# A change to a kernel

A Trainium2 kernel in raw Bass. Each change is traced through the code before it is run; then its result is given, and at the end why.

## The inputs

From the reference program:

~~~python
D_MODEL = 1024
BATCH = 1
SEQ = 256
DEPTH = 2
GRID_W = 64
CTX_LEN = 256
Q_BLOCK = 128
ROPE_BASE = 10000.0
NORM_EPS = 1e-6
H_A = 8
N_A = 64
RW = H_A * N_A
DECAY_LORA = 64
ICLR_LORA = 64
GATE_LORA = 128
GN_EPS = 64e-5
RWKV_COLS = 3 * RW + 2 * DECAY_LORA + 2 * ICLR_LORA + GATE_LORA
H_B = 4
DIFF_HD = 64
DIFF_QK = H_B * 2 * DIFF_HD
DIFF_V = H_B * 2 * DIFF_HD
DIFF_COLS = 2 * DIFF_QK + DIFF_V
H_C = 8
Q_LORA = 384
KV_LORA = 256
MLA_NOPE = 64
MLA_ROPE = 32
MLA_V = 64
MLA_COLS = Q_LORA + KV_LORA + MLA_ROPE
N_BRANCH = 3
BRANCH_W = RW
GATE_COLS = N_BRANCH * D_MODEL
N_IN = RWKV_COLS + DIFF_COLS + MLA_COLS + GATE_COLS
D_FF = -(-8 * D_MODEL // (3 * 256)) * 256
kernel_name = 'hybrid_rwkv7_diffattn_mla_prefix_dit_block'
~~~

The reference program's inputs, by name, type and shape:

~~~text
x: float32 [1, 256, 1024]
c: float32 [1, 1024]
ctx: float32 [1, 256, 1024]
c_ctx: float32 [1024]
ada_w: float32 [2, 1024, 6144]
ada_b: float32 [2, 6144]
norm1_g: float32 [2, 1024]
norm2_g: float32 [2, 1024]
w_in: float32 [2, 1024, 7200]
rwkv_shift_mu: float32 [2, 2, 1920]
rwkv_w0: float32 [2, 2, 512]
rwkv_w2: float32 [2, 2, 64, 512]
rwkv_a0: float32 [2, 2, 512]
rwkv_a2: float32 [2, 2, 64, 512]
rwkv_g2: float32 [2, 128, 512]
rwkv_k_k: float32 [2, 512]
rwkv_k_a: float32 [2, 512]
rwkv_r_k: float32 [2, 8, 64]
rwkv_ln_w: float32 [2, 512]
rwkv_ln_b: float32 [2, 512]
diff_lambda: float32 [2, 4, 64]
diff_subln_g: float32 [2, 128]
mla_q_norm_g: float32 [2, 384]
mla_kv_norm_g: float32 [2, 256]
mla_w_uq: float32 [2, 384, 768]
mla_w_uk: float32 [2, 256, 512]
mla_w_uv: float32 [2, 256, 512]
w_branch: float32 [2, 3, 512, 1024]
w_out: float32 [2, 1024, 1024]
ffn_w_gate: float32 [2, 1024, 2816]
ffn_w_up: float32 [2, 1024, 2816]
ffn_w_down: float32 [2, 2816, 1024]
final_norm_g: float32 [1024]
~~~

## The kernel

This version passes the check below. Parts that the changes do not touch are left out, as marked.

~~~python
import math
from contextlib import ExitStack
import numpy as np
import concourse.bass as bass
from concourse import mybir
F32 = mybir.dt.float32
F32R = mybir.dt.float32r
ALU = mybir.AluOpType
ACT = mybir.ActivationFunctionType
AX = mybir.AxisListType
P = 128
DEPTH, D, KT = 2, 1024, 8
T, HALF = 512, 256
C = 64
NCH = T // C
RW, RT = 512, 4
W_COLS = 7200
A0, B0, C0, G0 = 0, 1920, 1920 + 1536, 1920 + 1536 + 672
DFF, FT = 2816, 22
EPS = 1e-6
GN_EPS = 64e-5
# ... lines 22 to 28 stand in the diff
MLA_SCALE = 96 ** -0.5
IDENT, MASK, ONES, BONES, PERM, PERM32, COSB, SINB, COSC, SINC, INSIDE = (
    0, 128, 256, 384, 512, 640, 768, 1024, 1280, 1536, 1792)
NTAB = INSIDE + NCH * (C + 1)
MU, N1, N2, W0, A0C, KKC, KAC, RKC, LNW, LNB, SUBG, QNG, KVG, NPAR = (
# ... lines 34 to 63 left out
class Plan:
# ... lines 65 to 69 left out
    def mark(self, name, *key, by=1):
        self.count[name] = self.count.get(name, 0) + by
        self.at[(name, *key)] = self.count[name]
        return self.sem_of(name), by
    def dma(self, name, *key):
        return self.mark(name, *key, by=16)
    def when(self, name, *key):
        return self.sem_of(name), (self.known.at[(name, *key)] if self.known else 1)
    def job(self, *key):
        n = len(self.jobs)
        self.jobs[key] = n
        return n
# ... lines 82 to 90 left out
        key = self.known.release[n] if self.known else ("x",)
        return self.when(*key[1:]) if key[0] == "mark" else self.full(*key)
    def half_read(self, m):
        key = self.known.read[m] if self.known else ("x",)
# ... lines 95 to 97 left out
def weight_chunks(w, l):
# ... lines 99 to 104 left out
    if l == 0:
        yield from ada(0, 0)
# ... lines 107 to 127 left out
    for d in range(4):
        yield from attention_branches(d)
    if l == DEPTH - 1:
        for d in range(8):
            yield from rwkv_gate(d)
    for d in range(4, 8):
        yield from attention_branches(d)
    yield from ada(l, 1)
    yield from ada(l, 2)
    if l + 1 < DEPTH:
        yield from ada(l + 1, 0)
        for d in range(4):
            yield from rwkv_gate(d)
    for d in range(8):
        yield from rwkv_branch(d)
        if l < DEPTH - 1 and d + 4 < 8:
            yield from rwkv_gate(d + 4)
    for j in range(4):
        yield ("O", j), 8, 256, [(0, 256, 0, 8, cols(w["w_out"][l], 256 * j, 256))]
# ... lines 147 to 153 left out
def split_halves(l):
    def left_right(name, slots):
        for half in range(2):
            yield name, half, (0, 8), (P * half, P * half + P), slots
    early, gates, late = ("early", 3), ("early", 2), ("late", 4)
    for j in range(4):
        yield from left_right(("B", j), early)
# ... lines 161 to 163 left out
    yield from left_right(("C", 0), early)
    yield from left_right(("C", 1), early)
    yield ("C", 2), 0, (0, 8), (0, P), early
    yield ("C", 2), 1, (0, 8), (P, P + 96), early
    for j in range(7):
        yield from left_right(("A", j), early)
    yield ("A", 7), 0, (0, 8), (0, P), early
    for d in range(4):
        yield from left_right(("G12", d), gates)
    if l == DEPTH - 1:
        for d in range(8):
            yield ("G0", d), 0, (0, 8), (0, P), gates
    for d in range(4, 8):
        yield from left_right(("G12", d), gates)
# ... lines 178 to 183 stand in the diff
                yield (name, j), half, (0, 8), (P * half, P * half + P), late
    for d in range(4):
        for kc, nk in enumerate((8, 8, 6)):
            for half in range(2):
                yield ("FD", d, kc), half, (0, nk), (P * half, P * half + P), late
# ... lines 189 to 192 left out
def build(nc, w, tab, out, plan, ctx):
# ... lines 194 to 199 left out
    mark, dma, when, full, drained, drain = plan.mark, plan.dma, plan.when, plan.full, plan.drained, plan.drain
# ... lines 201 to 210 left out
    ring = sb("ring", [P, NW, WSLOT])
# ... lines 212 to 215 left out
    csil = sb("csil", [P, KT, 2])
    mods_all = sb("mods", [P, DEPTH, 48, 2])
    gsc_all = sb("gsc", [P, DEPTH, 2, KT, 2])
# ... lines 219 to 237 left out
    def rounded(name, kb, shape):
        return nc.alloc_sbuf_tensor_at(name, [P, *shape], F32R, offset=arena_at + int(1024 * kb))
    w_lo = nc.alloc_sbuf_tensor_at("w_lo", [P, NW, WSLOT], F32R, offset=ring_at)
    w_hi = {"early": rounded("w_hi_early", 124.25, [3, KT * P]), "late": rounded("w_hi_late", 136, [4, KT * P])}
# ... lines 242 to 247 stand in the diff
    def f_hi(k, toks):
        return f_hi_a[:, k, toks] if k < 12 else f_hi_b[:, k - 12, toks]
    H = view(0, [KT, T])
    X = view(16, [KT, T])
    M = view(32, [KT, T])
# ... lines 253 to 268 left out
    TOKS = view(48, [4, KT * P])
    TOK = view(146, [KT * P])
# ... lines 271 to 289 left out
    NB = view(136.25, [C, C])
    NT = view(112, [C * C // 4])
    NTP = view(108.25, [(C - CSPLIT) * C])
# ... lines 293 to 301 left out
    X2 = view(56, [KT, T])
# ... lines 303 to 306 left out
    m12_dram = dram("m12_spill", [P, KT, T])
    xdram = dram("x_spill", [P, KT * T])
# ... lines 309 to 324 left out
    chunk_at, split_at = {}, {}
# ... lines 326 to 330 left out
    split_list = [(l, *item) for l in range(DEPTH) for item in split_halves(l)]
    hi_slot, hi_before, last_in, turn = {}, {}, {}, {}
    for m, (l, name, half, _, _, (slots, count)) in enumerate(split_list):
        split_at[(l, name, half)] = m
# ... lines 335 to 338 left out
    def half_views(m, ring_tensor):
        l, name, half, (k0, k1), (c0, c1), _ = split_list[m]
        n = chunk_at[(l, name)]
        _, nk, nn, _ = chunk_list[n]
        slot = ring_tensor[:, n % NW, 0:nk * nn].rearrange("p (k n) -> p k n", n=nn)
# ... lines 344 to 349 stand in the diff
            groups[4:4] = [("G0", d) for d in range(0, 8, 2)]
        first = split_at[(l, ("G12", 0), 0)]
        return groups, first
    block = ctx.enter_context(nc.Block())
    @block.sync
    def _(sp):
# ... lines 356 to 365 left out
        for l in range(DEPTH):
# ... lines 367 to 371 left out
            for name, nk, nn, parts in weight_chunks(w, l):
                if n >= NW:
                    sp.wait_ge(*plan.released(n - NW))
                slot = ring[:, n % NW, 0:nk * nn].rearrange("p (k n) -> p k n", n=nn)
# ... lines 376 to 387 left out
    def _(pool):
# ... lines 389 to 391 left out
        for l in range(DEPTH):
            for key in [("fd", l - 1, k) for k in range(KT)] if l else [("xin", i, h) for i in range(4) for h in range(2)]:
# ... lines 394 to 401 left out
                rows = slice(HALF * h, HALF * h + HALF)
                src = v_dram[rows, :].rearrange("t (h v) -> h t v", h=8)[:, ::-1, :]
                pool.dma_start(vr_dram[rows, :].rearrange("t (h v) -> h t v", h=8), src).then_inc(*dma("v_reversed", l))
            for i in range(8):
                pool.wait_ge(*when("bk", l, i))
# ... lines 407 to 412 stand in the diff
                pool.wait_ge(*when(f"b_spilled{i % 2}", l, i))
            pool.wait_ge(*when("v_reversed", l))
            def chunk_early(c):
                b = c % 2
                name = f"chunk_in{b}"
                pool.dma_start(cA[:, b], a_dram[c]).then_inc(*dma(name, l, c))
                pool.dma_start(cB[:, b], b_dram[c]).then_inc(*dma(name, l, c))
                pool.dma_start(cV[C:P, b, 0], v_dram[C * c:C * c + C, :]).then_inc(*dma(name, l, c))
                pool.dma_start(cV[C:P, b, 1], vr_dram[C * c:C * c + C, :]).then_inc(*dma(name, l, c))
            for c in range(2):
                chunk_early(c)
# ... lines 424 to 430 stand in the diff
                if 2 <= s < CSPLIT:
                    pool.wait_ge(*when("inverse_col", l, s))
                nc.gpsimd.tensor_tensor(tmp, NB[:, 0:s, s:s + 1].broadcast_to([P, s, n]), NB[:, s:s + 1, t0:C].broadcast_to([P, s, n]), ALU.mult).then_inc(*mark("inverse_term", l, s))
                pool.wait_ge(*when("inverse_term", l, s))
                nc.gpsimd.tensor_tensor(NB[:, 0:s, t0:C], NB[:, 0:s, t0:C], tmp, ALU.add).then_inc(*mark("inverse_right", l, s))
                pool.wait_ge(*when("inverse_right", l, s))
            pool.wait_ge(*when("inverted", l))
            pool.dma_start(i_dram.rearrange("u s t -> u (s t)"), NB.rearrange("p s t -> p (s t)")).then_inc(*dma("inverse_out", l))
# ... lines 439 to 463 left out
    def _(pe):
        chunk_no = [0]
        chunk_of = {}
        def job(*key):
            n = plan.job(*key)
            if n >= NBANK:
                pe.wait_ge(sem_of(f"psum_drained{n % NBANK}"), n // NBANK)
            return PS[n % NBANK]
# ... lines 472 to 474 left out
        def weights(l, *name):
            n = chunk_no[0]
            chunk_no[0] += 1
            got, nk, nn, _ = chunk_list[n]
            assert got == name, (got, name)
            pe.wait_ge(*when(f"weights_in{n % NW}", n))
            chunk_of[name] = n
            return ring[:, n % NW, 0:nk * nn].rearrange("p (k n) -> p k n", n=nn)
        def release(name, *key):
            plan.release[chunk_of[name]] = key
        def sum_rows(key, tiles, lhs, toks, sq=SQ):
            ps = job(*key)
# ... lines 487 to 493 left out
        def project(key, wt, c0, m, rhs, nk, ps_rows=slice(0, P), n=T, ready=None):
            ps = job(*key)
            for k in range(nk):
                if ready:
                    pe.wait_ge(*ready(k))
                mm = pe.matmul(ps[ps_rows, 0:n], wt[:, k, c0:c0 + m], rhs(k), start=(k == 0), stop=(k == nk - 1))
            mm.then_inc(*done(*key))
# ... lines 501 to 506 left out
                plan.read[m] = ("mark", "half_read", m)
        def project_split(key, l, name, half, x_hi, x_lo, n, first=0, last=None, ready=None, rows=slice(0, P)):
            m = split_at[(l, name, half)]
            lo, hi, _ = half_views(m, w_lo)
# ... lines 511 to 517 stand in the diff
                pe.matmul(ps, hi[:, k, :], x_hi(first + k), start=(first + k == 0), stop=False, skip_group_check=True)
                pe.matmul(ps, hi[:, k, :], x_lo(first + k), start=False, stop=False, skip_group_check=True)
                mm = pe.matmul(ps, lo[:, k, :], x_hi(first + k), start=False, stop=(first + k == last - 1), skip_group_check=True)
            half_is_read(m, mm, *(key if first + nk == last else ()))
        def project_h(key, l, name, half, toks, **more):
            job(*key)
            project_split(key, l, name, half, lambda k: h_hi[:, k, toks], lambda k: h_lo[:, k, toks], toks.stop - toks.start, **more)
        pe.wait_ge(*when("tables"))
        for i in range(4):
            pe.wait_ge(*when(f"tok{i}"))
            for h in range(2):
                ps = job("xin", i, h)
# ... lines 530 to 532 left out
        def modulation(l, part):
            for j in range(8 * part, 8 * part + 8):
                wt = weights(l, "ada", l, j)
                ps = job("ada", l, j)
                for k in range(KT):
                    mm = pe.matmul(ps[0:2, 0:256], csil[:, k, :], wt[:, k, :], start=(k == 0), stop=(k == KT - 1))
                mm.then_inc(*done("ada", l, j))
                release(("ada", l, j), "ada", l, j)
        def modulation_columns(l, part):
            pe.wait_ge(*when(f"mods_in_{l}_{part}"))
            ps = job("modt", l, part)
            pe.transpose(ps[:, 0:32], mrow[:, part, :], cst[0:32, IDENT:IDENT + 32]).then_inc(*done("modt", l, part))
        for l in range(DEPTH):
            pe.wait_ge(*when(f"prow2_{l}"))
            ps = job("par2", l)
# ... lines 548 to 550 left out
        for l in range(DEPTH):
            pe.wait_ge(*when(f"prow_{l}"))
            ps = job("par", l)
            pe.transpose(ps[:, 0:NPAR], prow[0:NPAR, l, 0, :], cst[0:NPAR, IDENT:IDENT + NPAR]).then_inc(*done("par", l))
        modulation_columns(0, 0)
        for l in range(DEPTH):
            o = outs(l)
            no = o.stop - o.start
            sum_rows(("n1", l), KT, ones, slice(0, T), SQH)
            for j in range(4):
                weights(l, "B", j)
                for jj in range(2):
                    b = 2 * j + jj
                    tk = o if b < 4 else slice(0, T)
                    project_h(("qk", l, b), l, ("B", j), jj, tk, ready=(lambda k: when("h1", l, k)) if b == 0 else None)
                    if b >= 1:
                        pe.wait_ge(*drained("qk", l, b - 1))
                        ps = job("qkrot", l, b - 1)
                        pe.matmul(ps[:, 0:HALF], cst[:, PERM:PERM + P], QK[:, b - 1, LAT], start=True, stop=True).then_inc(*done("qkrot", l, b - 1))
                release(("B", j), "qk", l, 2 * j + 1)
            for j in range(2):
                weights(l, "B", 4 + j)
                pss = [job("vd", l, j, t) for t in range(4)]
# ... lines 574 to 580 stand in the diff
                            kk = 4 * half + k
                            pe.matmul(pss[t][:, 0:256], h_hi[:, kk, tt], hi[:, k, :], start=(kk == 0), stop=False, skip_group_check=True)
                            pe.matmul(pss[t][:, 0:256], h_lo[:, kk, tt], hi[:, k, :], start=False, stop=False, skip_group_check=True)
                            mm = pe.matmul(pss[t][:, 0:256], h_hi[:, kk, tt], lo[:, k, :], start=False, stop=(kk == KT - 1), skip_group_check=True)
                        if half and t < 3:
# ... lines 586 to 589 left out
            ps = job("qkrot", l, 7)
            pe.matmul(ps[:, 0:HALF], cst[:, PERM:PERM + P], QK[:, 7, LAT], start=True, stop=True).then_inc(*done("qkrot", l, 7))
            for b in range(6):
                if b % 2 == 0:
                    weights(l, "C", b // 2)
# ... lines 595 to 600 left out
            ps = job("krot", l)
# ... lines 602 to 604 left out
            for j in range(2):
                wt = weights(l, "uq", j)
                for hh in range(4):
                    h = 4 * j + hh
                    project(("mq", l, h), wt, 96 * hh, 96, lambda k: ZC[:, k, o], 3, ps_rows=slice(0, 96), n=no)
                    if h >= 1:
                        pe.wait_ge(*drained("mq", l, h - 1))
                        ps = job("mqrot", l, h - 1)
# ... lines 613 to 616 left out
            wt = weights(l, "uk")
            for j in range(4):
                project(("mk", l, j), wt, P * j, P, lambda k: ZC[:, 3 + k, :], 2)
            release(("uk",), "mk", l, 3)
            wt = weights(l, "uv")
            for t in range(4):
                ps = job("mv", l, t)
                for k in range(2):
                    mm = pe.matmul(ps[:, :], ZC[:, 3 + k, P * t:P * t + P], wt[:, k, :], start=(k == 0), stop=(k == 1))
# ... lines 626 to 628 left out
            ps = job("mqrot", l, 7)
            pe.matmul(ps[64:96, 0:HALF], cst[64:96, PERM32:PERM32 + 32], MQ[64:96, 7, LAT], start=True, stop=True).then_inc(*done("mqrot", l, 7))
            units = attention_units(l)
            def scores(i):
                kind, h, q, nk = units[i]
                qs = slice(P * q, P * q + P)
                if kind == "diff":
# ... lines 636 to 638 left out
                    for c in range(2):
                        ps = job("sc", l, i, c)
                        pe.matmul(ps[:, 0:P * nk], QK[64 * c:64 * c + 64, h, qs], QK[64 * c:64 * c + 64, 4 + h, 0:P * nk],
                                  start=True, stop=True).then_inc(*done("sc", l, i, c))
                else:
# ... lines 644 to 649 left out
                    ps = job("sc", l, i, 0)
                    pe.matmul(ps[:, 0:P * nk], MQ[0:96, h, qs], MK[0:96, h, 0:P * nk], start=True, stop=True).then_inc(*done("sc", l, i, 0))
            def transposed(i):
                kind, h, q, nk = units[i]
                pe.wait_ge(*when("probs", l, i))
                ps = job("pt", l, i)
# ... lines 656 to 706 left out
            def branch12(d):
# ... lines 708 to 711 left out
                wt = weights(l, "W12", d)
# ... lines 713 to 770 left out
            for p in range(4):
                pe.wait_ge(*when("rkk", l, p))
                ps = job("bonus", l, p)
                pe.matmul(ps[:, 0:no], bones, BV[:, p, o], start=True, stop=True).then_inc(*done("bonus", l, p))
# ... lines 775 to 783 left out
            for c in range(NCH):
                b = c % 2
                pe.wait_ge(*when(f"chunk_in{b}", l, c))
                for g in range(2):
                    ps = job("U", l, c, g)
# ... lines 789 to 798 left out
                for g in range(2):
                    ps = job("SA", l, c, g)
# ... lines 801 to 808 left out
                for g in range(2):
                    pe.wait_ge(*drained("SA", l, c, g))
                    if yjobs:
                        ps = job("Y", l, c, g)
# ... lines 813 to 820 left out
                    ps = job("S", l, c, g)
# ... lines 822 to 831 left out
            for p in range(4):
                pe.wait_ge(*when("ysum", l, p))
                ps = job("gmean", l, p)
                pe.matmul(ps[:, 0:no], bones, Y[:, 0, p, o], start=True, stop=True).then_inc(*done("gmean", l, p))
            if l < DEPTH - 1:
                gate0(0)
            for p in range(4):
                pe.wait_ge(*when("ysq", l, p))
                ps = job("gvar", l, p)
                pe.matmul(ps[:, 0:no], bones, RO[0][:, p, o], start=True, stop=True).then_inc(*done("gvar", l, p))
# ... lines 842 to 844 left out
            for p in range(4):
                ps = job("lora_g", l, p)
                pe.matmul(ps[:, 0:no], lora[:, 2, P * p:P * p + P], ZS[:, 14, o], start=True, stop=True).then_inc(*done("lora_g", l, p))
            if l < DEPTH - 1:
                gate0(3)
            for d in range(8):
                wt = weights(l, "W0", d)
                if d == 0:
                    for p in range(4):
                        pe.wait_ge(*drained("lora_g", l, p))
                ps = job("w0", l, d)
                for k in range(4):
                    mm = pe.matmul(ps[:, 0:no], wt[:, k, :], YA[:, k, o], start=(k == 0), stop=(k == 3))
                mm.then_inc(*done("w0", l, d))
# ... lines 859 to 870 stand in the diff
                weights(l, "FG", j)
                weights(l, "FU", j)
                for jj in range(2):
                    for key, name in ((("fg", l, 2 * j + jj), "FG"), (("fu", l, 2 * j + jj), "FU")):
                        project_h(key, l, (name, j), jj, o, ready=(lambda k: when("h2", l, k)) if key[2] == 0 and name == "FG" else None)
                release(("FG", j), "fg", l, 2 * j + 1)
                release(("FU", j), "fu", l, 2 * j + 1)
            for dp in range(4):
                for jj in range(2):
                    job("fd", l, 2 * dp + jj)
                for kc, (k0, k1) in enumerate(((0, 8), (8, 16), (16, 22))):
                    weights(l, "FD", dp, kc)
                    for jj in range(2):
                        project_split(("fd", l, 2 * dp + jj), l, ("FD", dp, kc), jj, lambda k: f_hi(k, o), lambda k: f_lo[:, k, o], no,
                                      first=k0, last=FT, ready=(lambda k: when("ffn_hidden", l, k)) if dp == 0 and jj == 0 else None)
                    plan.release[chunk_of[("FD", dp, kc)]] = plan.read[split_at[(l, ("FD", dp, kc), 1)]]
        sum_rows(("nf",), KT, ones, LAT, SQH)
        for k in range(KT):
            pe.wait_ge(*when("final", k))
        for i in range(2):
            for h in range(2):
                ps = job("xout", i, h)
# ... lines 893 to 896 left out
    def _(act):
        A = nc.scalar.activation
        def step(ins):
            ins.then_inc(*mark("act_step", plan.count.get("act_step", 0)))
            act.wait_ge(sem_of("act_step"), plan.count["act_step"])
        def weights_rounded(m):
            raw, hi, n = half_views(m, ring)
            act.wait_ge(*when(f"weights_in{n % NW}", n))
            if hi_before[m] is not None:
                act.wait_ge(*plan.half_read(hi_before[m]))
            A(hi, raw, ACT.Copy).then_inc(*mark("w_hi", m))
        def squares(key, src, tiles, toks, sq=SQ):
# ... lines 909 to 919 left out
        for i in range(4):
            for h in range(2):
                act.wait_ge(*full("xin", i, h))
                A(X[:, 4 * h:4 * h + 4, P * i:P * i + P], bank("xin", i, h)[:, :].rearrange("p (k t) -> p k t", k=4), ACT.Copy).then_inc(*drain("xin", i, h))
        rows_before = [None]
        def modulation(l, part):
            for h in range(2):
# ... lines 927 to 929 left out
                for j in js:
# ... lines 931 to 933 left out
                    A(AROWF[0:2, h, 256 * (j % 4):256 * (j % 4) + 256], bank("ada", l, j)[0:2, 0:256], ACT.Copy).then_inc(*drain("ada", l, j))
# ... lines 935 to 938 left out
        def modulation_back(l, part):
            for h in range(2):
                act.wait_ge(*when(f"mods_out{h}", l, part))
            act.dma_start(mrow[:, part, :], m_dram[l, part].rearrange("s (j n) -> (s j) n", n=P)).then_inc(*dma(f"mods_in_{l}_{part}"))
        for l in range(DEPTH):
            act.wait_ge(*full("par2", l))
            A(par2[:, l, :], bank("par2", l)[:, 0:NPAR2], ACT.Copy).then_inc(*drain("par2", l))
# ... lines 946 to 950 left out
        for l in range(DEPTH):
            act.wait_ge(*full("par", l))
            A(par[:, l, :], bank("par", l)[:, 0:NPAR], ACT.Copy).then_inc(*drain("par", l))
# ... lines 954 to 957 left out
        for l in range(DEPTH):
            mods = mods_all[:, l]
            o = outs(l)
            no = o.stop - o.start
# ... lines 962 to 974 left out
            for b in range(8):
                tk = o if b < 4 else slice(0, T)
                act.wait_ge(*full("qk", l, b))
                A(QK[:, b, tk], bank("qk", l, b)[:, 0:tk.stop - tk.start], ACT.Copy).then_inc(*drain("qk", l, b))
                weights_rounded(b0 + b + 3)
            for j in range(2):
# ... lines 981 to 983 left out
                for t in range(4):
                    act.wait_ge(*full("vd", l, j, t))
                    A(VD[:, t, 256 * j:256 * j + 256], bank("vd", l, j, t)[:, 0:256], ACT.Copy).then_inc(*drain("vd", l, j, t))
            weights_rounded(b0 + 14)
            for b in range(6):
# ... lines 989 to 991 left out
                A(ZC[rows, b, tk], bank("zc", l, b)[rows, 0:tk.stop - tk.start], ACT.Copy).then_inc(*drain("zc", l, b))
# ... lines 993 to 1000 left out
            for h in range(8):
                act.wait_ge(*full("mq", l, h))
                A(MQ[0:96, h, o], bank("mq", l, h)[0:96, 0:no], ACT.Copy).then_inc(*drain("mq", l, h))
# ... lines 1004 to 1008 left out
            for t in range(4):
                act.wait_ge(*full("mv", l, t))
                A(MV[:, t, :], bank("mv", l, t)[:, :], ACT.Copy).then_inc(*drain("mv", l, t))
# ... lines 1012 to 1021 left out
            def evacuate(i):
# ... lines 1023 to 1026 left out
                A(PT[:, i % 2, 0:P * nk], bank("pt", l, i)[:, 0:P * nk], ACT.Copy).then_inc(*drain("pt", l, i))
            def attended(i):
# ... lines 1029 to 1031 left out
                if kind == "diff":
                    A(YB[:, h, qs], bank("av", l, i)[:, 0:P], ACT.Copy).then_inc(*drain("av", l, i))
                else:
                    r = slice(64 * (h % 2), 64 * (h % 2) + 64)
                    A(YC[r, h // 2, qs], bank("av", l, i)[r, 0:P], ACT.Copy).then_inc(*drain("av", l, i))
# ... lines 1037 to 1052 left out
            for b in range(15):
                lo = l == 1 and (b < 4 or b == 14)
# ... lines 1055 to 1058 left out
                A(ZS[:, b, tk], bank("za", l, b)[:, 0:tk.stop - tk.start], ACT.Copy, scale=mu0[:, b:b + 1]).then_inc(*mark("zs_own", l, b))
# ... lines 1060 to 1078 left out
            groups, gate_half = gate_groups(l)
# ... lines 1080 to 1084 left out
            for c in range(NCH):
# ... lines 1086 to 1088 left out
                A(VT[0:C, c % 4, :], bank("vtok", l, c)[0:C, :], ACT.Copy).then_inc(*drain("vtok", l, c))
# ... lines 1090 to 1111 left out
            def turned(i):
                for g in range(2):
# ... lines 1114 to 1116 left out
                    A(BKT[:, i % 2, 4 * g:4 * g + 4, :], bank("bkt", l, i, g)[:, :].rearrange("p (c n) -> p c n", c=4), ACT.Copy).then_inc(*drain("bkt", l, i, g))
            def gate12(d):
                for g in range(2):
# ... lines 1120 to 1122 left out
                    A(GS[:, g, 0:no], bank("g12", l, d, g)[:, 0:no], ACT.Sigmoid).then_inc(*drain("g12", l, d, g))
# ... lines 1124 to 1134 left out
            def merged12_out(d):
                act.wait_ge(*when("m12", l, d))
                act.dma_start(m12_dram[:, d, 0:no], GS[:, 0, 0:no]).then_inc(*dma("m12_out", l, d))
            def beside_scores(j):
# ... lines 1139 to 1141 left out
                elif l == DEPTH - 1 and j < 8:
                    for d in (2 * j - 8, 2 * j - 7):
                        act.wait_ge(*full("g0", l, d))
                        A(M[:, d, 0:no], bank("g0", l, d)[:, 0:no], ACT.Sigmoid).then_inc(*drain("g0", l, d))
# ... lines 1146 to 1165 left out
            for c in range(NCH):
                act.dma_start(NB[16 * c:16 * c + 16], a_dram[c, 0:C, :, 0:C].rearrange("s u t -> u s t")).then_inc(*dma("nb_in", l))
# ... lines 1168 to 1173 left out
            act.dma_start(M[:, :, o], m12_dram[:, :, 0:no]).then_inc(*dma("m12_back", l))
# ... lines 1175 to 1182 left out
            for c in range(NCH):
                for g in range(2):
# ... lines 1185 to 1187 left out
                    A(R[0:C, 4 * g:4 * g + 4, :], bank("U", l, c, g)[0:C, :].rearrange("p (i n) -> p i n", i=4), ACT.Copy).then_inc(*drain("U", l, c, g))
                if not (l and c < 4):
                    for g in range(2):
# ... lines 1191 to 1195 left out
                        A(dst, bank("Y", l, c, g)[:, 0:4 * C].rearrange("p (i t) -> p i t", i=4), ACT.Copy).then_inc(*drain("Y", l, c, g))
            def gate0(d):
                if l < DEPTH - 1:
                    act.wait_ge(*full("g0", l, d))
                    if d >= 4:
                        act.wait_ge(*when("merged", l, d - 4))
                    A(GATE[:, d % 4, 0:no], bank("g0", l, d)[:, 0:no], ACT.Sigmoid).then_inc(*drain("g0", l, d))
            if l < DEPTH - 1:
                for g in range(2):
                    act.wait_ge(*full("S", l, NCH - 1, g))
                for d in range(4):
                    weights_rounded(split_at[(l, ("G0", d), 0)])
            for p in range(4):
                act.wait_ge(*drained("gmean", l, p))
                A(RO[0][:, p, o], Y[:, 0, p, o], ACT.Square).then_inc(*mark("ysq", l, p))
            gate0(0)
            for p in range(4):
                act.wait_ge(*drained("gvar", l, p))
                A(RO[1][:, p, o], RO[1][:, p, o], ACT.Sqrt).then_inc(*mark("groot", l, p))
            for d in range(1, 8):
# ... lines 1216 to 1221 stand in the diff
            for k in range(KT):
                act.wait_ge(*drained("wo", l, k))
            squares(("n2", l), lambda k: X2[:, k, o], KT, o, SQH)
            root(("n2", l), o)
            for k in range(KT):
# ... lines 1227 to 1230 left out
            for f in range(FT):
                act.wait_ge(*full("fg", l, f))
                A(f_raw[:, f, o], bank("fg", l, f)[:, 0:no], ACT.Sigmoid).then_inc(*mark("fsg", l, f))
                if f:
                    act.wait_ge(*drained("fu", l, f - 1))
                    A(f_hi(f - 1, o), f_raw[:, f - 1, o], ACT.Copy).then_inc(*mark("f_hi", l, f - 1))
                weights_rounded(m0 + 2 * f + 4)
                weights_rounded(m0 + 2 * f + 1 + 4)
            act.wait_ge(*drained("fu", l, FT - 1))
            A(f_hi(FT - 1, o), f_raw[:, FT - 1, o], ACT.Copy).then_inc(*mark("f_hi", l, FT - 1))
            for m in range(m0 + 2 * FT + 4, m0 + 2 * FT + 24):
                weights_rounded(m)
        for k in range(KT):
            act.wait_ge(*drained("fd", DEPTH - 1, k))
        squares(("nf",), lambda k: X[:, k, LAT], KT, LAT, SQH)
        root(("nf",), LAT)
        for i in range(2):
            for h in range(2):
# ... lines 1249 to 1251 left out
                A(TOK[:, 512 * h:512 * h + 512], bank("xout", i, h)[:, :], ACT.Copy).then_inc(*drain("xout", i, h))
    @block.vector
    def _(dve):
        V = nc.vector
        def step(ins):
            ins.then_inc(*mark("dve_step", plan.count.get("dve_step", 0)))
            dve.wait_ge(sem_of("dve_step"), plan.count["dve_step"])
        def weights_rest(m):
# ... lines 1260 to 1266 stand in the diff
            V.tensor_scalar(RS[:, toks], ps[:, 0:toks.stop - toks.start], 1.0 / n, EPS, ALU.mult, ALU.add).then_inc(*drain(*key))
            dve.wait_ge(*when("root", *key))
            step(V.reciprocal(RS[:, toks], RS[:, toks]))
        def modulation_columns(l, part):
# ... lines 1271 to 1273 left out
            V.tensor_tensor(mods[:, js, :], bank("modt", l, part)[:, 0:32].rearrange("p (s j) -> p j s", s=2),
                            par2[:, l, ADAB + 16 * part:ADAB + 16 * part + 16].unsqueeze(2).broadcast_to([P, 16, 2]), ALU.add).then_inc(*drain("modt", l, part))
            if part != 1:
                n, sc, g = (0, 8, N1) if part == 0 else (1, 32, N2)
                dve.wait_ge(*drained("modt", l, part))
                step(V.scalar_tensor_tensor(gsc_all[:, l, n], mods[:, sc:sc + 8, :], 1.0,
                                            par[:, l, g:g + 8].unsqueeze(2).broadcast_to([P, 8, 2]), ALU.add, ALU.mult))
# ... lines 1281 to 1283 left out
        for l in range(DEPTH):
            lam, lamv = lam_all[:, l], lamv_all[:, l]
            dve.wait_ge(*when(f"lamv_{l}"))
            for j in range(2):
                step(V.tensor_tensor(lamv[:, 128 * j:128 * j + 64], lamv[:, 128 * j:128 * j + 64], lamv[:, 128 * j + 64:128 * j + 128], ALU.mult))
# ... lines 1289 to 1293 left out
        for l in range(DEPTH):
            o = outs(l)
            no = o.stop - o.start
# ... lines 1297 to 1299 left out
            step(V.tensor_tensor(lam[:, 2:3], lam[:, 0:1], lam[:, 1:2], ALU.subtract))
            step(V.tensor_scalar(lam[:, 2:3], lam[:, 2:3], lam_init, None, ALU.add))
            V.tensor_scalar(subg[:, :], pcol[:, SUBG:SUBG + 1], 1.0 - lam_init, None, ALU.mult)
            step(V.tensor_tensor(mu0[:, :], pcol[:, MU:MU + 15], pcol[:, MU + 15:MU + 30], ALU.add))
            V.tensor_scalar(mu0[:, :], mu0[:, :], -1.0, 1.0, ALU.mult, ALU.add).then_inc(*mark("mu0", l))
            step(V.tensor_scalar(kaneg[:, :], pcol[:, KAC:KAC + 4], -1.0, 1.0, ALU.mult, ALU.add))
            b0 = split_at[(l, ("B", 0), 0)]
            for m in range(3):
                weights_rest(b0 + m)
            mean_square(("n1", l), D, slice(0, T))
            dve.wait_ge(*when("x_spilled", l))
            def modulated(name, x, n, shift, halves):
                def rest(k):
                    for s in halves:
                        tk = slice(HALF * s, HALF * s + HALF)
                        dve.wait_ge(*when(f"{name}_hi", l, k, s))
                        V.scalar_tensor_tensor(h_lo[:, k, tk], h_raw[:, k, tk], mods[:, shift + k, s:s + 1],
                                               h_hi[:, k, tk].bitcast(F32), ALU.add, ALU.subtract).then_inc(*mark(name, l, k))
                for k in range(KT):
# ... lines 1319 to 1324 left out
                rest(KT - 1)
            modulated("h1", X, 0, 0, (0, 1))
            def rope(raw, x, cosc, sinc, rows, name, key, n):
                dve.wait_ge(*full(*raw))
                r = ROT[rows, n % 2, :]
                V.tensor_tensor(r, bank(*raw)[rows, 0:HALF], cst[rows, sinc:sinc + HALF], ALU.mult).then_inc(*drain(*raw))
                step(V.tensor_tensor(x, x, cst[rows, cosc:cosc + HALF], ALU.mult))
                dve.wait_ge(*drained(*raw))
                V.tensor_tensor(x, x, r, ALU.add).then_inc(*mark(name, *key))
            allp = slice(0, P)
            q32 = slice(64, 96)
            weights_rest(b0 + 3)
            for b in range(8):
                weights_rest(b0 + b + 4)
                if b == 7:
                    weights_rest(b0 + 12)
                    weights_rest(b0 + 13)
                rope(("qkrot", l, b), QK[:, b, LAT], COSB, SINB, allp, "qk_ready", (l, b), b)
            for m in range(14, 18):
                weights_rest(b0 + m)
# ... lines 1345 to 1354 left out
            V.tensor_copy(MK[q32, :, :], ZC[q32, 5:6, :].broadcast_to([32, 8, T])).then_inc(*mark("mk_rope", l))
# ... lines 1356 to 1365 left out
            def normalised(i):
# ... lines 1367 to 1372 left out
                if kind == "diff":
                    step(V.tensor_scalar(PR[:, i % 3, 1, 0:n], PR[:, i % 3, 1, 0:n], rsum[:, 1, i:i + 1], lam[:, 2:3], ALU.mult, ALU.mult))
                    V.scalar_tensor_tensor(PR[:, i % 3, 0, 0:n], PR[:, i % 3, 0, 0:n], rsum[:, 0, i:i + 1], PR[:, i % 3, 1, 0:n],
                                           ALU.mult, ALU.subtract).then_inc(*mark("probs", l, i))
# ... lines 1377 to 1386 left out
            for b in range(15):
                lo = l == 1 and (b < 4 or b == 14)
# ... lines 1389 to 1395 left out
                V.scalar_tensor_tensor(s[:, :, 0:HALF - 1], z[:, :, 1:HALF], pcol[:, MU + 15 + b:MU + 16 + b], s[:, :, 0:HALF - 1],
                                       ALU.mult, ALU.add).then_inc(*drain("za", l, b))
# ... lines 1398 to 1408 left out
                if b - 2 in KK_AT:
                    p = KK_AT.index(b - 2)
                    dve.wait_ge(*drained("kkn", l, p))
                    step(V.tensor_scalar(RK[:, p, :], RK[:, p, :], 1e-12, None, ALU.max))
                    step(V.reciprocal(RK[:, p, :], RK[:, p, :]))
                    V.tensor_tensor(KK[:, p, :], KK[:, p, :], RK[:, p, :], ALU.mult).then_inc(*mark("kk", l, p))
            groups, gate_half = gate_groups(l)
            def gates_rest(i):
                if i < len(groups):
                    for half in range(2):
                        weights_rest(gate_half + 2 * i + half)
            gates_rest(0)
# ... lines 1421 to 1423 left out
            def scaled(i):
# ... lines 1425 to 1431 left out
                V.tensor_tensor_scan(E65, cst[:, INSIDE:INSIDE + NCH * (C + 1)], W65, 0.0, ALU.mult, ALU.add).then_inc(*mark("scanned", l, i))
# ... lines 1433 to 1435 left out
                step(V.tensor_scalar(TA, AI, pcol[:, KAC + p:KAC + p + 1], kaneg[:, p:p + 1], ALU.mult, ALU.add))
                step(V.tensor_tensor(TA, TA, k, ALU.mult))
# ... lines 1438 to 1440 left out
                else:
                    step(V.scalar_tensor_tensor(GT[:, o], TA[:, o], pcol[:, RKC + p:RKC + p + 1], r[:, o], ALU.mult, ALU.mult))
                    V.tensor_tensor(BV[:, p, o], BV[:, p, o], GT[:, o], ALU.add).then_inc(*mark("rkk", l, p))
# ... lines 1444 to 1447 left out
                for h in range(2):
# ... lines 1449 to 1452 left out
                    else:
                        ins = V.tensor_tensor(ar[:, cs, C:P], directed(r, d)[:, h], e[:, cs, 1:C + 1], ALU.mult)
                ins.then_inc(*mark("ar", l, i))
            def scaled_back(i):
# ... lines 1457 to 1465 left out
                for h in range(2):
                    cs = slice(4 * h, 4 * h + 4)
                    V.tensor_tensor(BK[:, cs, 0:C], directed(TB, d)[:, h], r3[:, cs, :], ALU.mult)
                    ins = V.tensor_tensor(BK[:, cs, C:P], directed(TA, d)[:, h], r3[:, cs, :], ALU.mult)
                ins.then_inc(*mark("bk", l, i))
            def masked(i):
                for g in range(4):
# ... lines 1473 to 1475 left out
                    V.tensor_tensor(AS[:, g], bank("A", l, i, g)[:, :].rearrange("p (c n) -> p c n", c=4),
                                    cst[:, MASK:MASK + P].unsqueeze(1).broadcast_to([P, 4, P]), ALU.mult).then_inc(*drain("A", l, i, g))
            def merged12(d):
                for g in range(2):
                    dve.wait_ge(*full("w12", l, d, g))
                    dve.wait_ge(*drained("g12", l, d, g))
                    V.tensor_tensor(GS[:, g, 0:no], bank("w12", l, d, g)[:, 0:no], GS[:, g, 0:no], ALU.mult).then_inc(*drain("w12", l, d, g))
                for g in range(2):
                    dve.wait_ge(*drained("w12", l, d, g))
                V.tensor_tensor(GS[:, 0, 0:no], GS[:, 0, 0:no], GS[:, 1, 0:no], ALU.add).then_inc(*mark("m12", l, d))
            scaled(0)
            scaled_back(0)
# ... lines 1488 to 1495 stand in the diff
                    scaled_back(i + 1)
                masked(i)
            for p in range(4):
                dve.wait_ge(*full("bonus", l, p))
                V.tensor_tensor(BV[:, p, o], bank("bonus", l, p)[:, 0:no], ZS[:, 8 + p, o], ALU.mult).then_inc(*drain("bonus", l, p))
            pieces = (("weights", 5), ("merge", 4), ("weights", 6), ("merge", 5), ("weights", 7), ("merge", 6), ("merge", 7))
            at = (0, 0, 10, 14, 21, 25, 35) if l == 0 else (0, 0, 0, 0, 4, 8, 13)
            def beside_inverse(s):
                for (kind, d), when_due in zip(pieces, at):
                    if when_due == s and kind == "weights":
                        gates_rest(d + (4 if l == DEPTH - 1 else 0))
# ... lines 1507 to 1512 left out
            for s in range(1, CSPLIT - 1):
                n = CSPLIT - 1 - s
                tmp = NT[:, 0:s * n].rearrange("p (j t) -> p j t", t=n)
                step(V.tensor_tensor(tmp, NB[:, 0:s, s:s + 1].broadcast_to([P, s, n]), NB[:, s:s + 1, s + 1:CSPLIT].broadcast_to([P, s, n]), ALU.mult))
# ... lines 1517 to 1523 stand in the diff
            for c in range(NCH):
                b = c % 2
                for g in range(2):
                    dve.wait_ge(*full("SA", l, c, g))
                    dve.wait_ge(*when(f"chunk_in{b}", l, c))
                    V.tensor_copy(cV[0:C, b, g, :], bank("SA", l, c, g)[0:C, :]).then_inc(*drain("SA", l, c, g))
                for g in range(2):
# ... lines 1531 to 1534 left out
                    for ii in range(4):
                        i = 4 * g + ii
                        for hh in range(2):
                            r = slice(C * hh, C * hh + C)
                            ins = V.scalar_tensor_tensor(S[r, i, r], S[r, i, r], dend[r, i, c:c + 1],
                                                         ps[r, P * ii + C * hh:P * ii + C * hh + C], ALU.mult, ALU.add)
# ... lines 1541 to 1545 left out
            for p in range(4):
# ... lines 1547 to 1549 left out
                V.tensor_tensor(Y[:, 0, p, o], Y[:, 0, p, o], Y[:, 1, p, o], ALU.add).then_inc(*mark("ysum", l, p))
            if l < DEPTH - 1:
                for d in range(4):
                    weights_rest(split_at[(l, ("G0", d), 0)])
            for p in range(4):
                dve.wait_ge(*full("gmean", l, p))
                V.scalar_tensor_tensor(Y[:, 0, p, o], bank("gmean", l, p)[:, 0:no], -1.0 / 64, Y[:, 0, p, o], ALU.mult, ALU.add).then_inc(*drain("gmean", l, p))
            for p in range(4):
                dve.wait_ge(*full("gvar", l, p))
                V.tensor_scalar(RO[1][:, p, o], bank("gvar", l, p)[:, 0:no], 1.0 / 64, GN_EPS, ALU.mult, ALU.add).then_inc(*drain("gvar", l, p))
            for p in range(4):
                dve.wait_ge(*when("groot", l, p))
                step(V.reciprocal(RO[1][:, p, o], RO[1][:, p, o]))
                step(V.scalar_tensor_tensor(Y[:, 0, p, o], Y[:, 0, p, o], pcol[:, LNW + p:LNW + p + 1], RO[1][:, p, o], ALU.mult, ALU.mult))
# ... lines 1564 to 1569 stand in the diff
                    weights_rest(split_at[(l, ("G0", d + 4), 0)])
                dve.wait_ge(*full("w0", l, d))
                dve.wait_ge(*drained("g0", l, d))
                gate = GATE[:, d % 4, 0:no] if l < DEPTH - 1 else M[:, d, 0:no]
# ... lines 1574 to 1579 stand in the diff
                for s in sides(l):
                    tk = slice(HALF * s, HALF * s + HALF)
# ... lines 1582 to 1587 stand in the diff
            mean_square(("n2", l), D, o)
            modulated("h2", X2, 1, 24, sides(l))
            def hidden_rest(f):
                dve.wait_ge(*when("f_hi", l, f))
                V.tensor_tensor(f_lo[:, f, o], f_raw[:, f, o], f_hi(f, o).bitcast(F32), ALU.subtract).then_inc(*mark("ffn_hidden", l, f))
            for f in range(FT):
                dve.wait_ge(*when("fsg", l, f))
                V.tensor_tensor(f_raw[:, f, o], bank("fg", l, f)[:, 0:no], f_raw[:, f, o], ALU.mult).then_inc(*drain("fg", l, f))
                weights_rest(m0 + 2 * f + 4)
# ... lines 1597 to 1600 left out
                V.tensor_tensor(f_raw[:, f, o], bank("fu", l, f)[:, 0:no], f_raw[:, f, o], ALU.mult).then_inc(*drain("fu", l, f))
                weights_rest(m0 + 2 * f + 1 + 4)
            hidden_rest(FT - 1)
            for k in range(KT):
                if k % 2 == 0:
                    m1 = m0 + 2 * FT + 4 + 3 * k
                    for m in range(m1, min(m1 + 6, m0 + 2 * FT + 24)):
                        weights_rest(m)
                dve.wait_ge(*full("fd", l, k))
                for s in sides(l):
                    tk = slice(HALF * s, HALF * s + HALF)
                    ins = V.scalar_tensor_tensor(X[:, k, tk], bank("fd", l, k)[:, tk.start - o.start:tk.stop - o.start],
                                                 mods[:, 40 + k, s:s + 1], X2[:, k, tk], ALU.mult, ALU.add)
                ins.then_inc(*drain("fd", l, k))
        mean_square(("nf",), D, LAT)
        for k in range(KT):
# ... lines 1617 to 1621 left out
def program(new_bass, shapes):
    plan = None
    for _ in range(2):
# ... lines 1625 to 1632 left out
def kernel(**inputs):
    import concourse.bacc as bacc
    from concourse.bass_utils import run_bass_kernel_spmd
# ... lines 1636 to 1640 left out
~~~

## The check

Each version is built for the chip and then run in the instruction-level simulator with its race detector on. The run must end, and the outputs must be finite and agree with the reference within bounds. A version can fail by a data race, a semaphore race, a deadlock, NaN or inf, wrong values, a read of memory that it has not written, or a refusal by the build. The simulator fills memory that was never written with NaN and refuses most reads of bytes that still belong to an earlier tile.

## Change 1, to the kernel above

~~~diff
--- before.py
+++ after.py
@@ -22,7 +22,7 @@
 DECAY = math.exp(-0.5)
 NBANK = 8
 BN_AT, KK_AT = (0, 2, 4, 6), (8, 9, 10, 11)
-CSPLIT = 56
+CSPLIT, LATE = 56, 50
 NW, WSLOT = 4, 2048
 LAT = slice(HALF, T)
 DIFF_SCALE = 64 ** -0.5
@@ -178,6 +178,8 @@
     if l < DEPTH - 1:
         for d in range(8):
             yield ("G0", d), 0, (0, 8), (0, P), late
+    for j in range(4):
+        yield from left_right(("O", j), late)
     for j in range(11):
         for half in range(2):
             for name in ("FG", "FU"):
@@ -242,6 +244,7 @@
     h_hi = rounded("h_hi", 0, [KT, T])
     h_lo = rounded("h_lo", 16, [KT, T])
     h_raw = view(16, [KT, T])
+    m_hi, m_lo = rounded("m_hi", 118, [KT, T]), rounded("m_lo", 32, [KT, T])
     f_lo = rounded("f_lo", 72, [FT, T])
     f_raw = view(72, [FT, T])
     f_hi_a, f_hi_b = rounded("f_hi_a", 32, [12, T]), rounded("f_hi_b", 116, [FT - 12, T])
@@ -344,6 +347,11 @@
         slots, i = hi_slot[m]
         hi = w_hi[slots][:, i, 0:(k1 - k0) * (c1 - c0)].rearrange("p (k n) -> p k n", n=c1 - c0)
         return slot[:, k0:k1, c0:c1], hi, n
+    def rest_name(m):
+        l, name = split_list[m][0:2]
+        groups, first = gate_groups(l)
+        on_gpsimd = 2 <= m - first < 2 * (5 if l < DEPTH - 1 else 9)
+        return "w_lo_gpsimd" if on_gpsimd else "w_lo"
     def gate_groups(l):
         groups = [("G12", d) for d in range(8)]
         if l == DEPTH - 1:
@@ -407,6 +415,13 @@
                 if i:
                     pool.wait_ge(*full("bkt", l, i - 1, 1))
                 nc.gpsimd.tensor_tensor(BH, BK, dend[:, i, :].unsqueeze(2).broadcast_to([P, NCH, P]), ALU.mult).then_inc(*mark("bh", l, i))
+                if i < 4 or l == DEPTH - 1:
+                    groups, gate_half = gate_groups(l)
+                    for m in range(gate_half + 2 * i + 2, gate_half + 2 * i + 4):
+                        raw, hi, _ = half_views(m, ring)
+                        lo, _, _ = half_views(m, w_lo)
+                        pool.wait_ge(*when("w_hi", m))
+                        nc.gpsimd.tensor_tensor(lo, raw, hi.bitcast(F32), ALU.subtract).then_inc(*mark(rest_name(m), m))
             for g in range(4):
                 pool.wait_ge(*when(f"a_spilled{g}", l, 7))
             for i in (6, 7):
@@ -424,7 +439,7 @@
             pool.wait_ge(*when("nb_in", l))
             for i in (6, 7):
                 pool.wait_ge(*when(f"r_spilled{i % 2}", l, i))
-            for s in range(1, C - 1):
+            for s in range(1, LATE):
                 t0 = max(s + 1, CSPLIT)
                 n = C - t0
                 tmp = NTP[:, 0:s * n].rearrange("p (j t) -> p j t", t=n)
@@ -511,7 +526,7 @@
             ps = bank(*key)[rows, 0:n]
             nk = split_list[m][3][1]
             last = first + nk if last is None else last
-            pe.wait_ge(*when("w_lo", m))
+            pe.wait_ge(*when(rest_name(m), m))
             for k in range(nk):
                 if ready:
                     pe.wait_ge(*ready(first + k))
@@ -574,7 +589,7 @@
                 for half in range(2):
                     m = split_at[(l, ("B", 4 + j), half)]
                     lo, hi, _ = half_views(m, w_lo)
-                    pe.wait_ge(*when("w_lo", m))
+                    pe.wait_ge(*when(rest_name(m), m))
                     for t in range(4):
                         tt = slice(P * t, P * t + P)
                         for k in range(4):
@@ -859,12 +874,13 @@
                 release(("W0", d), "w0", l, d)
                 if l < DEPTH - 1 and d + 4 < 8:
                     gate0(d + 4)
-            for d in range(8):
-                pe.wait_ge(*when("merged", l, d))
             for j in range(4):
-                wt = weights(l, "O", j)
+                weights(l, "O", j)
                 for jj in range(2):
-                    project(("wo", l, 2 * j + jj), wt, P * jj, P, lambda k: M[:, k, o], KT, n=no)
+                    key = ("wo", l, 2 * j + jj)
+                    job(*key)
+                    project_split(key, l, ("O", j), jj, lambda k: m_hi[:, k, o], lambda k: m_lo[:, k, o], no,
+                                  ready=(lambda k: when("m_rest", l, k)) if key[2] == 0 else None)
                 release(("O", j), "wo", l, 2 * j + 1)
             sum_rows(("n2", l), KT, ones, o, SQH)
             for j in range(11):
@@ -1216,6 +1232,15 @@
                 gate0(d)
                 if l < DEPTH - 1 and d + 3 < 8:
                     weights_rounded(split_at[(l, ("G0", d + 3), 0)])
+            o0 = split_at[(l, ("O", 0), 0)]
+            for d in range(8):
+                act.wait_ge(*when("merged", l, d))
+                A(m_hi[:, d, o], M[:, d, o], ACT.Copy).then_inc(*mark("m_hi", l, d))
+                if d in (5, 6):
+                    for m in range(2):
+                        weights_rounded(o0 + 2 * (d - 5) + m)
+            for m in range(4, 8):
+                weights_rounded(o0 + m)
             m0 = split_at[(l, ("FG", 0), 0)]
             for m in range(m0, m0 + 4):
                 weights_rounded(m)
@@ -1260,7 +1285,7 @@
             raw, hi, n = half_views(m, ring)
             lo, _, _ = half_views(m, w_lo)
             dve.wait_ge(*when("w_hi", m))
-            V.tensor_tensor(lo, raw, hi.bitcast(F32), ALU.subtract).then_inc(*mark("w_lo", m))
+            V.tensor_tensor(lo, raw, hi.bitcast(F32), ALU.subtract).then_inc(*mark(rest_name(m), m))
         def mean_square(key, n, toks):
             dve.wait_ge(*full(*key))
             ps = bank(*key)
@@ -1488,8 +1513,6 @@
             for i in range(8):
                 if i + 1 < 8:
                     scaled(i + 1)
-                if i < 4 or l == DEPTH - 1:
-                    gates_rest(i + 1)
                 if i < 4:
                     merged12(i)
                 if i + 1 < 8:
@@ -1517,7 +1540,13 @@
                 V.tensor_tensor(NB[:, 0:s, s + 1:CSPLIT], NB[:, 0:s, s + 1:CSPLIT], tmp, ALU.add).then_inc(*mark("inverse_col", l, s + 1))
                 dve.wait_ge(*when("inverse_col", l, s + 1))
                 beside_inverse(s)
-            dve.wait_ge(*when("inverse_right", l, C - 2))
+            dve.wait_ge(*when("inverse_right", l, LATE - 1))
+            for s in range(LATE, C - 1):
+                t0 = max(s + 1, CSPLIT)
+                n = C - t0
+                tmp = NT[:, 0:s * n].rearrange("p (j t) -> p j t", t=n)
+                step(V.tensor_tensor(tmp, NB[:, 0:s, s:s + 1].broadcast_to([P, s, n]), NB[:, s:s + 1, t0:C].broadcast_to([P, s, n]), ALU.mult))
+                step(V.tensor_tensor(NB[:, 0:s, t0:C], NB[:, 0:s, t0:C], tmp, ALU.add))
             V.memset(NB.rearrange("p s t -> p (s t)")[:, 0:C * C:C + 1], 1.0).then_inc(*mark("inverted", l))
             V.memset(S, 0.0).then_inc(*mark("state_zero", l))
             dve.wait_ge(*when("state_zero", l))
@@ -1564,6 +1593,10 @@
                 step(V.scalar_tensor_tensor(Y[:, 0, p, o], Y[:, 0, p, o], pcol[:, LNB + p:LNB + p + 1], BV[:, p, o], ALU.add, ALU.add))
                 dve.wait_ge(*full("lora_g", l, p))
                 V.tensor_tensor(YA[:, p, o], bank("lora_g", l, p)[:, 0:no], Y[:, 0, p, o], ALU.mult).then_inc(*drain("lora_g", l, p))
+            def merge_rest(d):
+                dve.wait_ge(*when("m_hi", l, d))
+                V.tensor_tensor(m_lo[:, d, o], M[:, d, o], m_hi[:, d, o].bitcast(F32), ALU.subtract).then_inc(*mark("m_rest", l, d))
+            o0 = split_at[(l, ("O", 0), 0)]
             dve.wait_ge(*when("m12_back", l))
             for d in range(8):
                 if l < DEPTH - 1 and d + 4 < 8:
@@ -1574,6 +1607,12 @@
                 V.tensor_tensor(gate, bank("w0", l, d)[:, 0:no], gate, ALU.mult).then_inc(*drain("w0", l, d))
                 dve.wait_ge(*drained("w0", l, d))
                 V.tensor_tensor(M[:, d, o], M[:, d, o], gate, ALU.add).then_inc(*mark("merged", l, d))
+                if d:
+                    merge_rest(d - 1)
+                if d >= 6:
+                    for m in range(2):
+                        weights_rest(o0 + 2 * (d - 6) + m)
+            merge_rest(7)
             dve.wait_ge(*when("x_back", l))
             for k in range(KT):
                 dve.wait_ge(*full("wo", l, k))
@@ -1582,6 +1621,8 @@
                     ins = V.scalar_tensor_tensor(X2[:, k, tk], bank("wo", l, k)[:, tk.start - o.start:tk.stop - o.start],
                                                  mods[:, 16 + k, s:s + 1], X2[:, k, tk], ALU.mult, ALU.add)
                 ins.then_inc(*drain("wo", l, k))
+                if k < 4:
+                    weights_rest(o0 + k + 4)
             m0 = split_at[(l, ("FG", 0), 0)]
             for m in range(m0, m0 + 4):
                 weights_rest(m)
~~~

### Trace

1. The hunks, in order.
 - `LATE = 50` is added beside `CSPLIT = 56`.
 - `split_halves` yields eight "O" halves in the `late` slots (4 slots), between G0 and FG.
 - `m_hi` is placed at 118 KiB and `m_lo` at 32 KiB, both F32R [8, 512], 16 KiB per partition.
 - `rest_name(m)` picks the semaphore `w_lo_gpsimd` or `w_lo`.
 - Pool computes gate remainders after `bh`, for i below 4 or in the last layer.
 - Pool's inverse loop stops at s = 49.
 - PE waits on `rest_name(m)` in two places, and projects O from split halves.
 - Activation writes `m_hi` and rounds the O halves.
 - Vector drops `gates_rest(i + 1)`, takes inverse steps 50..62, writes `m_lo`, and computes the O remainders.

2. Space. `H`, `X`, `M` are `view(0)`, `view(16)`, `view(32)` with [8, 512] fp32, 16 KiB each, so `M` covers 32..48 KiB. `m_lo` at 32 covers the same bytes as `M`. Is the overlay intended? `m_lo[:, d, o] = M[:, d, o] - m_hi[:, d, o]` is an in-place elementwise subtract at identical addresses, fp32 sized on both sides. The last reader of `M[:, d]` besides this is Activation's `A(m_hi[:, d, o], M[:, d, o])`, and `merge_rest` waits `when("m_hi", l, d)`. The in-place order holds. `tensor_tensor` has one SBUF stream per operand and no 2-port mode per the Trainium skill's VectorE page, so identical in and out does not scramble.

3. `m_hi` at 118..134 KiB. What lives there? `f_hi_b` is at 116 with 10*2 KiB, 116..136, written only in the FFN. `w_hi["late"]` begins at 136 and holds 4*4 KiB = 16 KiB, to 152. `w_hi_early` is 124.25..136.25 (3*4 KiB). So `m_hi` overlaps the early slots at 124.25..134. The early slots serve B, C, A and, as `gates = ("early", 2)`, the G12 halves and last-layer G0; slots 0 and 1 reach 132.25. Are those all read before `m_hi` is written? `m_hi` d = 0 follows `merged` d = 0, which follows `w0` d = 0. PE issues W0 after branch12 of all eight d and after last-layer G0, in weight order. `w0`'s increment comes from a later matmul and PE matmuls complete in order, so the earlier gate reads are done. `NT` at 112 has 1024 fp32 = 4 KiB, 112..116. `NTP` at 108.25 is 8*64*4 = 2 KiB. `NB` at 136.25 has 16 KiB to 152.25. Other tenants of 118..134 sit in left-out lines; the printed lines do not place them.

4. f_hi_a at 32 is 24 KiB (12*2), 32..56, over `m_lo`. Is it written before PE finishes reading `m_lo`? `f_hi` follows `fu`, which PE issues after the O matmuls, and drained `fu` implies completion. Closed. `f_hi_b` over `m_hi` likewise.

5. O halves and `late` slot order. The late list for layer 0 is now G0 0..7, O (8 halves), FG/FU, FD. Activation's rounding order: G0 d 0..3, then d+3 within `gate0` d = 1..4 (G0 4..7), then O. `hi_before[m]` for O half 0 is G0 d = 4 with 4 slots if turns count in order; O half 3 precedes G0 d = 7; O 4..7 precede O 0..3; FG m0..m0+3 follow O 4..7. Where is G0 d = 4 read on PE? Inside the W0 loop, `gate0(d + 4)` at d = 0, and d = 7 at trip 3. Good: Activation's O rounding at d = 5 needs those reads only.

6. Does Activation block in a cycle? At d = 5 it waits `merged` 5, then `weights_rounded(o0)` waits `weights_in` for chunk O 0, loaded on the ring of NW = 4. Layer 0 chunks near the end: W0 3, G0 7, W0 4, 5, 6, 7, O 0. O 0 needs chunk four earlier, W0 4, released by `w0` 4. PE reaches w0 4 without Activation's O work. O 1 needs `w0` 5. It is used by halves 2 and 3 at d = 6. Sync is in order and meets both. O 2 needs W0 6 and O 3 W0 7, needed by halves 4..7. For halves 4..7 Activation waits half reads of O 0..3, which PE performs once `w_lo` and `m_rest` come.

7. Vector side. After merged d = 6: `merge_rest(5)` waits `m_hi` 5, then `weights_rest(o0 + 0)` and 1 wait `w_hi` of those, which Activation issues after `m_hi` 5. Activation needs only `merged` 5. At d = 7: `merge_rest(6)`, halves 2 and 3, rounded after `m_hi` 6. Then `merge_rest(7)` needs `merged` 7. No cycle. In the wo loop, k = 0 waits `full("wo", l, 0)`; PE needs halves 0 done and all `m_rest`. After k = 0, `weights_rest(o0 + 4)` waits Activation's rounding, which waits half 0's read. For k = 4 PE needs half 4, whose remainder Vector issues after k = 0. Good. Release ("O", j): "wo" 2j+1 is recorded.

8. Does PE wait for every reader of raw ring slot? `w_lo` is written into the ring in place; PE reads lo after `rest_name`. Fine. The `drain("wo")` users remain: Activation waits `drained("wo", l, k)` after it issued FG rounding m0..m0+3? Printed order: FG rounding m0..m0+3 precedes those waits. FG rounding needs O 4..7 read by PE, and chunk FG 0 in the ring replacing O 0, released by `wo` 1. FU 0 replaces O 1. Vector supplies halves 4..7 meanwhile. No cycle.

9. `rest_name` range. `gates_rest(0)` covers m - first in 0, 1. Layer 0: groups are 8, Pool runs i = 0..3, m = gate_half + 2..9, so m - first 2..9, and `2 <= m - first < 10` agrees. Last layer: groups inserted at index 4 are 4 G0 pairs, 12 in all; Pool i = 0..7 gives 2..17, and `< 18` agrees. Vector's `beside_inverse` calls `gates_rest(5..7)` for layer 0 and 9..11 for the last. `gates_rest` bound `i < len(groups)` holds. G12 groups hold two halves each and G0 pairs two singles; indices match.

10. Are the names of semaphores counted consistently? `mark` counts per name in issue order on one engine: Pool marks `w_lo_gpsimd`, Vector `w_lo`. Each semaphore has one incrementer. On Pool, instructions increment in order per the FIFO. Operands `lo`, `raw`, `hi` are SBUF, so Pool may read them.

11. Deadlock on Pool's new waits. Pool at i waits `w_hi` for halves 2i+2, 2i+3, rounded by Activation after slot halves 2i, 2i+1 are read by PE (2 slots). Slot reuse needs PE's G12 of i, using rest i: i = 0 from Vector, later from Pool's prior trip. Pool also waits `bk`, and `bkt` i-1 before `bh`. PE's placement of branch12(i) and Activation's rounding against `bh` i+1 lie in left-out lines. Previously Vector, which produces `bk`, waited at the same gate before `scaled_back(i+1)`; now Vector is freer and Pool, after `bh` i, waits for the same event. `bh` i was issued before it, so PE's use of `bh` i is not withheld. Pool's `(6, 7)` and `a_spilled` waits are after the loop. Does anything PE needs before branch12(i) depend on Pool past `bh` i? Formerly Vector's wait preceded `bk` i+1, so PE reached this gate read without `bk` i+1 and hence without `bh` i+1. The order is no tighter.

12. The inverse split. Pool now runs s = 1..49, with t0 = 56 and n = 8. Vector waits `inverse_right` of LATE - 1 = 49, then s = 50..62. At s = 50 it needs NB[0:50, 50] , final from Vector's own `inverse_col` steps, and NB[50, 56:64], row 50 being untouched by s <= 50 as rows 0:s only. At s = 54, t0 = 56; s = 55, t0 = 56; s = 56, t0 = 57, n = 7; s = 62, t0 = 63, n = 1, tmp 62 elements. Largest: 55*8 = 440, within NT's 1024. NT was Vector's own temp, ordered by `step` and by the wait on `inverse_col`. At s = 55 the column 55 needs Vector's s up to 54, done in the first loop (`range(1, 55)`). Each add is a `step`. Pool's `inverse_col` wait `2 <= s < CSPLIT` still exists for s to 49. `inverted` then follows. Pool's later `inverted` wait orders its read.

13. O precision: hi*hi, hi*lo, lo*hi drops lo*lo, as in other projections. `project_split` start at first+k == 0, `last = nk = 8`; key marked by `first + nk == last`. `ready` for key[2] == 0 waits every `m_rest`; later keys need no more, PE being in order. `when("merged")` in `m_rest` is implied. The left-out views remain the residual: GATE and YA are read while `m_hi` is written, yet PE's w0 d+1 reads YA during `m_hi` d; their offsets are left out.

14. Weighing. The riskiest access is `m_hi` at 118 KiB; its early-slot neighbours are closed by `act.wait_ge(*when("merged", l, d))`, and `m_lo` over `M` by `when("m_hi", l, d)`. No printed line yields a fault; the unseen views keep some doubt. The forecast is that the version passes.

Verdict before the run: it passes the check (chance of passing: 77 in 100).

### Result

The version deadlocked.

~~~text
DeadlockException: Deadlock detected!
simulate(): machine quiescent with 42 timeline(s) still parked — deadlock:
  core 0 I-14409: parked on SemWait { wait: SyncWait { sync_type: semaphore, id: 112, ant_name: Some("psum_full2"), wait_mode: sem_ge_imm, wait_value: Some(61), wait_reg: None }, receive_overhead_ns: 4 }
  core 0 I-18167: parked on SemWait { wait: SyncWait { sync_type: semaphore, id: 213, ant_name: Some("m_hi"), wait_mode: sem_ge_imm, wait_value: Some(1), wait_reg: None }, receive_overhead_ns: 7 }
  core 0 I-272: parked on SemWait { wait: SyncWait { sync_type: semaphore, id: 112, ant_name: Some("psum_full2"), wait_mode: sem_ge_imm, wait_value: Some(61), wait_reg: None }, receive_overhead_ns: 0 }
  core 0 I-5401: parked on SemWait { wait: SyncWait { sync_type: semaphore, id: 166, ant_name: Some("w_lo"), wait_mode: sem_ge_imm, wait_value: Some(48), wait_reg: None }, receive_overhead_ns: 29 }
[cut]
~~~

## Trying a fix

Three engines wait in a ring. Activation's wait for `psum_full2` 61 is likely layer 0's g0 6. PE waits for `w_lo` 48: 12 B, 6 C and 15 A halves make 33, `gates_rest(0)` 35, groups 5 to 7 make 41, so G0 6 is the 48th. Vector takes that remainder at the top of trip d = 2, but trip 1 ends in `merge_rest(0)`, parked on `m_hi` 1. Activation issues `m_hi` 0 only after `gate0(7)`, hence after g0 6 and 7. The added `if d: merge_rest(d - 1)` sets this off; layer 1 has no such gates. Vector must issue G0 7's remainder and merged 3 before its first `m_hi` wait. Lagging by four trips supplies both and leaves Activation's order alone.

~~~diff
--- before.py
+++ after.py
@@ -1608,10 +1608,11 @@
                 dve.wait_ge(*drained("w0", l, d))
                 V.tensor_tensor(M[:, d, o], M[:, d, o], gate, ALU.add).then_inc(*mark("merged", l, d))
-                if d:
-                    merge_rest(d - 1)
+                if d >= 4:
+                    merge_rest(d - 4)
                 if d >= 6:
                     for m in range(2):
                         weights_rest(o0 + 2 * (d - 6) + m)
-            merge_rest(7)
+            for d in range(4, 8):
+                merge_rest(d)
             dve.wait_ge(*when("x_back", l))
             for k in range(KT):
~~~

By the first `merge_rest`, at the end of trip 4, Vector has issued every G0 remainder and merged 3, so PE can finish g0 7 and Activation can reach `m_hi` 0. The O remainders at trips 6 and 7 need only `m_hi` 5 and 6, which follow merged 5 and 6. All eight `m_rest` marks still precede the first wo. What remains is a hidden fault: a left-out tenant of 118 to 134 KiB, or layer 1's order on Pool. Chance of passing: 77 in 100.

The patched version passed the check.

The run confirms that the ring is gone and that the check finds nothing else; it was not run on a chip. The patch cures the fault but puts `m_lo` off further than it must: the subtracts start at trip 4, in layer 1 too, where nothing needed the lag. A lag of three suffices. "Vector must issue" holds only while Activation's order stays; its copies could move up between its gates instead. The count of 12 B halves rests partly on left-out lines.

## Why change 1 failed

A wait can end only if the instruction it waits for, and everything ahead of that instruction on the producer's engine, need nothing that the waiting engine issues after the wait, directly or through another engine. Before the change, Vector's trip d in layer 0 waited on Activation only for `drained("g0", l, d)` and, for d below 4, for the `w_hi` of G0 d + 4. Before the loop or after `gate0(d + 1)` at the latest, Activation has what these need: neither asks for anything of Vector's loop later than trip d - 2, already issued.

A chip would hang as well: the Trainium skill's page on hangs lists an unsatisfiable set of semaphore waits as a cause.

The trace in hindsight. Step 7 went wrong. It began at d = 6, said "Activation needs only `merged` 5" and concluded "No cycle." It assumed that Activation was already in its new loop; step 6 likewise entered that loop at d = 5. Its "PE reaches w0 4 without Activation's O work" is false too: PE stops at G0 6, before w0 3, for a remainder that Vector makes only after `m_hi` 0.

No step ran the first trips of Vector's loop against the preceding Activation loop. Printed there are `if d >= 4:` with `act.wait_ge(*when("merged", l, d - 4))` inside `gate0`, and the `gate0(d)` loop ahead of the `m_hi` loop. `gate0(7)` needs `merged` 3, while `merge_rest(0)` stops Vector after `merged` 1. That alone shows the cycle.

Step 5 stated part of `hi_before` backwards: "O half 3 precedes G0 d = 7; O 4..7 precede O 0..3". With four late slots, O halves 0 to 3 follow G0 4 to 7, and O halves 4 to 7 follow O halves 0 to 3. This did not change its conclusion. Step 11's "The order is no tighter" says too much: Pool's remainders of trip i now also follow `bh` i, for which no printed line made `gates_rest(i + 1)` on Vector wait. The passing run shows no deadlock from it. The residual doubt in step 13 went to buffer overlap, which the failure does not concern; the patched version keeps the same placements and passes.

To carry over. When a change makes one engine wait, inside a loop, for another engine's new instruction, place that instruction in the producer's full program order and run the loop's first trips, checking whether it or anything ahead of it needs, directly or through another engine, something that the consumer issues only after the wait.
